# A change to a kernel

A Trainium2 kernel in raw Bass. Each change is traced through the code before it is run; then its result is given, and at the end why.

## The inputs

From the reference program:

~~~python
D_MODEL = 1024
BATCH = 1
SEQ = 256
DEPTH = 2
GRID_W = 64
CTX_LEN = 256
Q_BLOCK = 128
EPS = 1e-6
ROPE_BASE = 10000.0
N_MOD = 6
SC_WIDTH = D_MODEL // 2
SC_IN = 3 * SC_WIDTH
SC_KERNEL = 3
MLA_V = 128
MLA_NOPE = 128
MLA_ROPE = 64
MLA_HEADS = (D_MODEL - SC_WIDTH) // MLA_V
MLA_Q_RANK = 3 * D_MODEL // 8
MLA_KV_RANK = D_MODEL // 4
EVEN_IN = SC_IN + MLA_Q_RANK + MLA_KV_RANK + MLA_ROPE
MLA_SCALE = (MLA_NOPE + MLA_ROPE) ** -0.5
DIFF_WIDTH = 3 * D_MODEL // 4
DIFF_HEAD = 64
DIFF_HEADS = DIFF_WIDTH // (2 * DIFF_HEAD)
DIFF_SCALE = DIFF_HEAD ** -0.5
FNET_WIDTH = D_MODEL - DIFF_WIDTH
FNET_GROUPS = 4
FNET_GROUP_DIM = FNET_WIDTH // FNET_GROUPS
ODD_IN = 3 * DIFF_WIDTH + FNET_WIDTH
D_FF = ((8 * D_MODEL // 3 + 127) // 128) * 128
N_EXPERTS = 8
TOP_K = 2
kernel_name = 'hybrid_diffusion_conv_mla_diffattn_fnet_moe'
_drawn_inputs = setup_inputs
def setup_inputs(seed: int = 0) -> dict:
    key = jax.random.key(seed)
    ks = iter(list(jax.random.split(key, 32)))
    ne, no = (DEPTH + 1) // 2, DEPTH // 2
    D, F, E = D_MODEL, D_FF, N_EXPERTS
    def nrm(shape, std):
        return std * jax.random.normal(next(ks), shape, jnp.float32)
    def gain(shape):
        return 1.0 + nrm(shape, 0.02)
    return {
        'x': nrm((BATCH, SEQ, D), 1.0),
        'c': nrm((BATCH, D), 1.0),
        'ctx': nrm((BATCH, CTX_LEN, D), 1.0),
        'c_ctx': nrm((D,), 1.0),
        'ev_mod_w': nrm((ne, D, N_MOD * D), 0.5 * D ** -0.5),
        'ev_mod_b': nrm((ne, N_MOD * D), 0.02),
        'ev_norm_g': gain((ne, 4, D)),
        'ev_w_in': nrm((ne, D, EVEN_IN), D ** -0.5),
        'ev_conv_w': nrm((ne, SC_KERNEL, SC_WIDTH), SC_KERNEL ** -0.5),
        'ev_q_norm_g': gain((ne, MLA_Q_RANK)),
        'ev_w_uq': nrm((ne, MLA_Q_RANK, MLA_HEADS * (MLA_NOPE + MLA_ROPE)), MLA_Q_RANK ** -0.5),
        'ev_kv_norm_g': gain((ne, MLA_KV_RANK)),
        'ev_w_ukv': nrm((ne, MLA_KV_RANK, MLA_HEADS * (MLA_NOPE + MLA_V)), MLA_KV_RANK ** -0.5),
        'ev_w_out': nrm((ne, D, D), D ** -0.5),
        'ev_ffn_gate': nrm((ne, D, F), D ** -0.5),
        'ev_ffn_up': nrm((ne, D, F), D ** -0.5),
        'ev_ffn_down': nrm((ne, F, D), F ** -0.5),
        'od_mod_w': nrm((no, D, N_MOD * D), 0.5 * D ** -0.5),
        'od_mod_b': nrm((no, N_MOD * D), 0.02),
        'od_norm_g': gain((no, 4, D)),
        'od_w_in': nrm((no, D, ODD_IN), D ** -0.5),
        'od_lambda': nrm((no, 4, DIFF_HEAD), 0.1),
        'od_subln_g': gain((no, 2 * DIFF_HEAD)),
        'od_w_out': nrm((no, D, D), D ** -0.5),
        'od_router': nrm((no, D, E), D ** -0.5),
        'od_exp_gate': nrm((no, E, D, F), D ** -0.5),
        'od_exp_up': nrm((no, E, D, F), D ** -0.5),
        'od_exp_down': nrm((no, E, F, D), F ** -0.5),
    }
def setup_inputs(seed=0):
    import zlib
    import numpy as np
    out = dict(_drawn_inputs(seed))
    spreads = {}
    factors = {'ev_q_norm_g': 4.879, 'ev_kv_norm_g': 7.227, 'od_subln_g': 4.159}
    for name, (base, spread) in spreads.items():
        noise = np.random.default_rng([zlib.crc32(name.encode()), seed]).standard_normal(out[name].shape)
        drawn = base * np.exp(spread * noise) if base else spread * noise
        out[name] = __import__('jax').numpy.asarray(drawn.astype(out[name].dtype))
    for name, factor in factors.items():
        out[name] = (out[name] * factor).astype(out[name].dtype)
    return out
~~~

## The kernel

This version passes the check below. Parts that the changes do not touch are left out, as marked.

~~~python
import math
from contextlib import ExitStack
import concourse.bass as bass
import numpy as np
from concourse import mybir
ALU = mybir.AluOpType
ACT = mybir.ActivationFunctionType
AX = mybir.AxisListType
F32 = mybir.dt.float32
F32R = mybir.dt.float32r
I32 = mybir.dt.int32
P = 128
D = 1024
KD = D // P
TL = 256
T = 512
# ... lines 17 to 21 left out
QR, KVR = 3, 2
# ... lines 23 to 27 left out
PIECE = 2048
N_MOD = 48
MOD_FIRST, MOD_WIN = 8, 18
WIN = 9
# ... lines 32 to 35 left out
JOINT = 4
M_WOUT, M_GU, M_DOWN, M_OIN, M_OOUT, MAIN = 9, 13, 35, 46, 56, 60
MOE_STREAM = 2 + NE * PER_EXPERT + AHEAD
EARLY_SLOTS = 3
OIN_COLUMNS = (0, 1, 2, 9, 3, 4, 5, 6, 7, 8)
SLOTS = 11
SPLITS = 3
def s_win(p):
    return MOD_FIRST + 3 * p
def s_mod(n):
    if n < MOD_FIRST:
        return n
    m = n - MOD_FIRST
    return MOD_FIRST + 3 * (m // 2) + 1 + m % 2 if m < MOD_WIN else MOD_FIRST + WIN + MOD_WIN + m - MOD_WIN
def s_main(i):
    if M_OIN <= i < M_OOUT:
        i = M_OIN + OIN_COLUMNS[i - M_OIN]
    return s_win(i) if i < WIN else S_WOUT + i - WIN
NORM_MODS, ATT_MODS, OUT_MODS, GAP_MODS = 12, 31, 35, 40
# ... lines 55 to 61 stand in the diff
            + mods(GAP_MODS + 6, N_MOD) + main(M_OIN + 4, MAIN))
# ... lines 63 to 68 stand in the diff
               ("qn", QR), ("kvn", KVR), ("subln", 1), ("lam", 4), ("router", 64)):
    VEC[_n] = (_at, _w)
    _at += _w
NVEC = _at
N_E1, N_Q, N_KV, N_EYL, N_EYC, N_E2L, N_E2C, N_EFL, N_EFC, N_O1L, N_O1C, N_OY, N_O2 = range(13)
LATENT, CONTEXT, ALL = (0, TL), (TL, T), (0, T)
NORM_DIM = {N_Q: QR * P, N_KV: KVR * P}
NORM_COLS = {N_EYL: LATENT, N_E2L: LATENT, N_EYC: CONTEXT, N_E2C: CONTEXT, N_EFL: LATENT, N_EFC: CONTEXT, N_O1L: LATENT,
             N_O1C: CONTEXT, N_OY: LATENT, N_O2: LATENT}
NORM_BANK = {N_EYC: 5, N_E2C: 5, N_EFC: 5, N_O1C: 5}
def each(n, count=KD):
    return [(n, k) for k in range(count)]
# ... lines 81 to 83 left out
SQ_ORDER = (each(N_E1) + each(N_Q, QR) + each(N_KV, KVR) + [(EY[h], p) for p, h in OUT_UNITS[:6]] + each(N_E2L)[:6]
            + [(N_EYC, 2)] + each(N_E2L)[6:] + [(N_EYC, 3)] + each(N_E2C) + each(N_EFL) + each(N_EFC)
            + each(N_O1L) + each(N_O1C) + each(N_OY) + each(N_O2))
T_ORDER = (each(N_E1) + each(N_Q, QR) + each(N_KV, KVR) + each(N_EYL)
           + [e for k in range(KD) for e in ((N_E2L, k), (N_EYC, k))] + each(N_E2C)
           + each(N_EFL) + each(N_EFC)[:2] + each(N_O1L) + each(N_EFC)[2:] + each(N_O1C) + each(N_OY))
ROOTS = [N_E1, N_Q, N_KV, N_EYL, N_E2L, N_EYC, N_E2C, N_EFL, N_EFC, N_O1L, N_O1C, N_OY, N_O2]
SQ_AT, T_AT, ROOT_AT = ({e: i for i, e in enumerate(order)} for order in (SQ_ORDER, T_ORDER, ROOTS))
# ... lines 92 to 104 left out
def rinv_free(n):
    lo, hi = NORM_COLS.get(n, ALL)
    older = [p for p in ROOTS[:ROOT_AT[n]] if NORM_COLS.get(p, ALL)[0] < hi and lo < NORM_COLS.get(p, ALL)[1]]
    return max([0] + [i + 1 for e, i in T_AT.items() if e[0] in older])
def sums_free(n):
    older = [ROOT_AT[p] + 1 for p in ROOTS[:ROOT_AT[n]] if bank_of(p) == bank_of(n)]
    return max([0] + older)
EVACS = ([("w", p) for p in range(WIN)] + [("o", u) for u in range(8)] + [("gu", u) for u in range(6)]
         + [("g", m) for m in range(3, NF)] + [("i", p) for p in range(10)] + [("t", p) for p in range(4)])
EVAC_AT = {e: i for i, e in enumerate(EVACS)}
def evac_by(e):
    kind, i = e
    return "dve" if kind in ("g", "gu") or kind == "w" and 2 <= i < 6 else "act"
def evac_banks(e):
    kind, i = e
    if kind in ("o", "gu"):
# ... lines 121 to 128 left out
    for kind, first, count in (("w", 0, WIN), ("g", M_GU, NF), ("i", M_OIN, 10), ("t", M_OOUT, 4)):
# ... lines 130 to 132 left out
    order = []
# ... lines 134 to 148 left out
def build(nc, x_d, vec_d, cst_d, rope_d, dft_d, uq_d, ukv_d, w_d, out_d):
    sent = nc.dram_tensor("sent", (NE * SLOTS_OF, D), F32).ap()
    back = nc.dram_tensor("back", (NE * SLOTS_OF, D), F32).ap()
    with ExitStack() as ctx:
# ... lines 153 to 155 left out
        def sem(name):
            if name not in sems:
                sems[name] = ctx.enter_context(nc.semaphore(name))
            return sems[name]
        ps = ctx.enter_context(nc.psum_tensor("ps", [P, 8, 512], F32))
        raw = sb("raw", [P, SLOTS * PIECE + 2 * (JOINT - 1)])
        wh = sb("wh", [P, SPLITS, PIECE], F32R)
        wl = sb("wl", [P, SPLITS, PIECE], F32R)
        ah = sb("ah", [P, KD, T], F32R)
        al = sb("al", [P, KD, T], F32R)
# ... lines 166 to 168 left out
        cst = sb("cst", [P, 5, P])
# ... lines 170 to 172 left out
        mod0 = sb("mod0", [P, 48, 2])
        mod1 = sb("mod1", [P, 48, 2])
        scl = sb("scl", [P, 2, 4, KD, 2])
# ... lines 176 to 210 left out
        xn = area(8192, KD, T)
# ... lines 212 to 238 left out
        xeh, xel = (a[:, 4:6, :].rearrange("p a b -> p (a b)").rearrange("p (k s) -> p k s", k=KD) for a in (ah, al))
# ... lines 240 to 244 left out
        def vc(name, a=0, b=None):
            o, w = VEC[name]
            return vec[:, o + a:o + (w if b is None else b)]
        router = vc("router").rearrange("p (k e) -> p k e", k=KD)
        lower = vc("mod_b0", 0, 64).rearrange("p (a b) -> p a b", a=NE)
        router_shift, shift_logits = vc("mod_b0", 64, 72), vc("mod_b0", 72, 80)
        diag = sq[:, :, :].rearrange("p a (b c) -> p (a b) c", c=P)
        def eight(at):
            return small[:, at:at + 16].rearrange("p (t e) -> p t e", t=2)
        L, ex, picked, rank = eight(16), eight(32), eight(48), eight(64)
# ... lines 255 to 261 stand in the diff
        sq_ready, ssq_done, root_ready, rinv_ready, t_ready = map(
            sem, ("sq_ready", "ssq_done", "root_ready", "rinv_ready", "t_ready"))
        consts_set = sem("consts_set")
        mod_h, mod_hi, mod_lo, res_done = map(sem, ("mod_h", "mod_hi", "mod_lo", "res_done"))
        mod_used = sem("mod_used")
        cond_ready, modv_ready, scales_ready = map(sem, ("cond_ready", "modv_ready", "scales_ready"))
        SENT = 4
        class Pass:
            def __init__(self, no):
                self.no = no
                self.J = PIECES * no
                self.used = MAIN + PIECES * no
# ... lines 274 to 284 stand in the diff
        def slot(n):
            return raw[:, n * PIECE:(n + 1) * PIECE]
        block = ctx.enter_context(nc.Block())
# ... lines 288 to 298 stand in the diff
                    heads = uq_d.rearrange("p k (h c) -> p k h c", h=HEADS)
                    for k in range(QR):
                        sp.dma_start(uq[:, k, 0:512].rearrange("p (h c) -> p h c", h=HEADS), heads[:, k, :, 0:P]
                                     ).then_inc(sem("uq_loaded"), 16)
                        sp.dma_start(uq[:, k, 512:768].rearrange("p (h c) -> p h c", h=HEADS), heads[:, k, :, P:192]
                                     ).then_inc(sem("uq_loaded"), 16)
                    sp.dma_start(ukv, ukv_d).then_inc(sem("ukv_loaded"), 16)
                if (kind, i) == ("main", M_OIN + 5):
# ... lines 307 to 324 stand in the diff
                    sp.wait_ge(res_done, RES_BEFORE[N_O2])
                if j == SLOTS - 1:
                    sp.wait_ge(sem("tok_f32"), len(tok_parts))
                if j == SLOTS - 2:
                    sp.wait_ge(sem("first_ps"), 2)
                    sp.wait_ge(sem("rows_moved"), 16 * SENT)
                sp.dma_start(slot(j), w_d[S_MOE + j]).then_inc(landed[j], 16)
            def load(J, turns, first):
                with sp.Fori(0, turns) as e:
                    for r in range(PER_EXPERT):
                        sp.wait_ge(w_lo, PER_EXPERT * e + (MAIN + J + r - SLOTS + 1))
                        sp.dma_start(slot((J + r) % SLOTS),
                                     w_d[bass.ds(PER_EXPERT * e + (S_MOE + first + r), 1)].rearrange("o p n -> (o p) n")
                                     ).then_inc(landed[(J + r) % SLOTS], 16)
                for i in range(first + PER_EXPERT * turns, PIECES):
                    J_i = J - first + i
                    sp.wait_ge(w_lo, MAIN + J_i - SLOTS + 1)
                    at = i if i < PIECES - 1 else i + 2
                    sp.dma_start(slot(J_i % SLOTS), w_d[S_MOE + at]).then_inc(landed[J_i % SLOTS], 16)
            load(SLOTS, NE - 1, SLOTS)
            sp.wait_ge(sem("count_ready"), 1)
            most = sp.value_load(cnt[0:1, 0:1], min_val=0, max_val=TL)
            with sp.If(most > P):
                sp.wait_ge(sem("out_ready"), 16)
                load(PIECES, NE - 1, 0)
                sp.wait_ge(sem("out_ready"), 32)
            for n in range(4):
                t, at = n // 2, 4 * (n % 2)
                sp.wait_ge(sem("out_ready"), 4 * n + 4)
                sp.dma_start(out_d[:, at:at + 4, t * P:(t + 1) * P], out_x[:, at:at + 4, t * P:(t + 1) * P]).then_inc(sem("stored"), 16)
            sp.wait_ge(sem("stored"), 16 * 4)
        @block.scalar
        def _(act):
            chain = [0]
            def link(ins):
                chain[0] += 1
                ins.then_inc(sem("act_chain"), 1)
                act.wait_ge(sem("act_chain"), chain[0])
            done = [0]
            def split(upto):
                while done[0] <= min(upto, MAIN - 1):
                    s = done[0]
                    act.wait_ge(*ring_landed("main", s))
                    if s == WIN - 1:
                        act.wait_ge(sem("key_doubled"), 1)
                    if s >= SPLITS:
                        act.wait_ge(w_used, s - SPLITS + 1)
                    for h in range(2):
                        act.activation(wh[:, s % SPLITS, half(h)], slot(ring_slot("main", s))[:, half(h)], ACT.Copy
                                       ).then_inc(w_hi, 1)
                    done[0] += 1
            squared = [0]
            def square(n, k, src):
# ... lines 378 to 382 left out
                W = int(np.prod(src.shape[1:]))
                act.activation(sq[:, j % 2, 0:W], src, ACT.Square).then_inc(sq_ready, 1)
# ... lines 385 to 390 left out
            def root(n):
                cols = cols_of(n)
                assert ROOT_AT[n] == rooted[0]
                rooted[0] += 1
                act.wait_ge(ssq_done, last_sq(n))
                if rinv_free(n):
                    act.wait_ge(t_ready, rinv_free(n))
                act.activation(rinv[:, cols], ps[:, bank_of(n), 0:cols.stop - cols.start], ACT.Ln, bias=eps[:, 0:1],
                               scale=1.0 / NORM_DIM.get(n, D)).then_inc(root_ready, 1)
                act.wait_ge(root_ready, ROOT_AT[n] + 1)
                act.activation(rinv[:, cols], rinv[:, cols], ACT.Exp, scale=-0.5).then_inc(rinv_ready, 1)
            def modulate(n, layer, which, shift, k, b):
                modv = (mod0, mod1)[layer]
                act.wait_ge(t_ready, T_AT[n, k] + 1)
                hs = halves_of(n)
                for i, c in enumerate(hs):
                    act.activation(b[:, i * TL:(i + 1) * TL], b[:, i * TL:(i + 1) * TL], ACT.Identity,
                                   bias=modv[:, shift + k, c:c + 1], scale=scl[:, layer, which, k, c:c + 1]).then_inc(mod_h, 1)
                act.wait_ge(mod_h, MOD_H_BEFORE[n] + len(hs) * (k + 1))
                act.activation(ah[:, k, cols_of(n)], b[:, 0:len(hs) * TL], ACT.Copy).then_inc(mod_hi, 1)
            act.wait_ge(vecs_loaded, 16)
            act.wait_ge(sem("cond_cleared"), 1)
            act.activation(condP[:, 2 * (JOINT - 1):].rearrange("p (k m) -> p k m", k=KD)[:, :, 0:2], vc("cond").rearrange("p (k c) -> p k c", k=KD), ACT.Silu).then_inc(cond_ready, 1)
            act.preload_act_table_set(LN_EXP)
            def rows(q):
                act.wait_ge(mod_used, JOINT * q + JOINT)
                if q >= 2:
                    act.wait_ge(sem("mod_cols"), q - 1)
# ... lines 419 to 435 stand in the diff
                if evac_by(("w", p)) == "dve":
                    continue
                act.wait_ge(w_used, p + 1)
                bank = 2 * (p % 2)
                dst = {0: (b_gate[:, 0, :], b_gate[:, 1, :]), 1: (b_gate[:, 2, :], b_gate[:, 3, :]),
                       6: (zq[:, 0, :], zq[:, 1, :]), 7: (zq[:, 2, :], zkv[:, 0, :]),
                       8: (zkv[:, 1, :], k_pe)}[p]
# ... lines 443 to 445 left out
            squares(N_Q, lambda k: zq[:, k, :], chunks=range(QR))
            squares(N_KV, lambda k: zkv[:, k, :], chunks=range(KVR))
            root(N_Q)
            for c in range(HEADS):
                act.wait_ge(sem("conv_ready"), c + 1)
                act.activation(ah[:, c, :], b_gate[:, c, :], ACT.Copy).then_inc(sem("conv_hi"), 1)
            root(N_KV)
            rows(2)
# ... lines 454 to 495 left out
            def out_unit(u):
                p, h = OUT_UNITS[u]
                if h:
                    act.wait_ge(w_used, M_WOUT + p + 1)
# ... lines 500 to 507 left out
            def gu_half(u):
                m, h = GU_UNITS[u]
                if h:
                    act.wait_ge(w_used, M_GU + m + 1)
# ... lines 512 to 553 left out
            def hidden_hi(f):
                if f >= 2:
                    if f % 2 == 0:
                        act.wait_ge(sem("f_used"), f // 2)
                    else:
                        act.wait_ge(w_used, M_DOWN + (f - 1) // 2)
                act.wait_ge(evac_dve, evacs(hidden_evac(f), "dve"))
                act.activation(sh[:, f % 2, :], hid[:, f, :], ACT.Copy).then_inc(sem("hid_hi"), 1)
            for m in range(3, NF):
# ... lines 563 to 567 left out
                act.wait_ge(w_used, s + 1)
# ... lines 569 to 576 left out
            act.wait_ge(w_used, M_DOWN + NF // 2)
# ... lines 578 to 588 left out
            def project(p):
                act.wait_ge(w_used, M_OIN + p + 1)
# ... lines 591 to 679 left out
            for h in range(DH):
# ... lines 681 to 683 left out
                act.activation(ah[:, h, 0:TL], o_o[:, h, :], ACT.Copy).then_inc(sem("o_hi"), 1)
            def first_split(j):
                act.wait_ge(landed[j], 16 * (early_landings[j] + 1))
                act.wait_ge(w_used, MAIN - SPLITS + j + 1)
                for h in range(2):
                    act.activation(wh[:, j, half(h)], slot(j)[:, half(h)], ACT.Copy).then_inc(w_hi, 1)
            for p in range(4):
# ... lines 691 to 696 left out
                act.wait_ge(w_used, s + 1)
# ... lines 698 to 703 left out
            for k in range(KD):
                squares(N_O2, lambda k: x[:, k, 0:TL], lambda k: act.wait_ge(res_done, 4 * KD + k + 1), chunks=(k,))
                act.activation(scaled_x[:, k, :], x[:, k, 0:TL], ACT.Copy, scale=scl[:, 1, 2, k, 0:1]).then_inc(sem("x_scaled"), 1)
# ... lines 707 to 719 left out
            def gathered(count):
                act.wait_ge(sem("xe_ps"), count)
                act.activation(xeh[:, :, :].rearrange("p a b -> p (a b)"),
                               ps[:, 6:8, :].rearrange("p a b -> p (a b)"), ACT.Copy).then_inc(sem("xe_h"), 1)
            def experts(no):
                at = Pass(no)
                def split_next(e, j):
                    J = at.J + j
                    act.wait_ge(landed[J % SLOTS], 3 * 16 * e + 16 * (early_landings[J % SLOTS] + J // SLOTS + 1))
                    act.wait_ge(w_used, PER_EXPERT * e + at.used + max(j - SPLITS + 1, 0))
                    for h in range(2):
                        act.activation(wh[:, J % SPLITS, piece_half(h)], slot(J % SLOTS)[:, piece_half(h)], ACT.Copy).then_inc(w_hi, 1)
                def silu(g, used):
                    act.wait_ge(w_used, used)
# ... lines 734 to 739 left out
                def result(e, pieces, banks):
                    if banks == 2:
                        act.wait_ge(w_used, PER_EXPERT * e + at.used + 2 + pieces)
# ... lines 743 to 759 left out
                if no:
                    act.wait_ge(w_lo, MAIN + at.J)
# ... lines 762 to 799 left out
        def _(dve):
            chain = [0]
            def link(ins):
                chain[0] += 1
                ins.then_inc(sem("dve_chain"), 1)
                dve.wait_ge(sem("dve_chain"), chain[0])
            done = [0]
            def split(upto):
                while done[0] <= min(upto, MAIN - 1):
                    s = done[0]
                    for h in range(2):
                        dve.wait_ge(w_hi, 2 * s + h + 1)
                        ins = dve.tensor_tensor(wl[:, s % SPLITS, half(h)], slot(ring_slot("main", s))[:, half(h)],
                                                wh[:, s % SPLITS, half(h)].bitcast(F32), ALU.subtract)
                    ins.then_inc(w_lo, 1)
                    done[0] += 1
            def inverse(n):
                dve.wait_ge(rinv_ready, ROOT_AT[n] + 1)
# ... lines 818 to 822 left out
            def normed(n, src, dst, k):
                counted(n, k, dve.tensor_tensor(dst, src, rinv[:, cols_of(n)], ALU.mult))
            def normed_stream(n, k):
                b = tmp[k % 2][:, 0:len(halves_of(n)) * TL]
                if MOD_BEFORE[n] + k >= 2:
                    dve.wait_ge(mod_lo, MOD_BEFORE[n] + max(k - 1, 0))
                normed(n, x[:, k, cols_of(n)], b, k)
            def low(n, k):
                dve.wait_ge(mod_hi, MOD_BEFORE[n] + k + 1)
                dve.tensor_tensor(al[:, k, cols_of(n)], tmp[k % 2][:, 0:len(halves_of(n)) * TL],
                                  ah[:, k, cols_of(n)].bitcast(F32), ALU.subtract).then_inc(mod_lo, 1)
# ... lines 834 to 843 left out
            def residual_add(n, layer, which, k, b):
                dve.wait_ge(t_ready, T_AT[n, k] + 1)
                for i, c in enumerate(halves_of(n)):
                    dve.scalar_tensor_tensor(
                        out=x[:, k, c * TL:(c + 1) * TL], in0=b[:, i * TL:(i + 1) * TL],
                        scalar=scl[:, layer, which, k, c:c + 1], in1=x[:, k, c * TL:(c + 1) * TL],
                        op0=ALU.mult, op1=ALU.add).then_inc(res_done, 1)
            def residual(n, src, layer, which):
                inverse(n)
                W = len(halves_of(n))
# ... lines 854 to 860 left out
            def flat(v):
                return v.rearrange("p a b -> p (a b)")
            def take_modulation(layer, lo, hi):
                split_quads = lambda v: v.rearrange("p (i a m) -> p i a m", a=2, m=4 * JOINT)
                modv = split_quads((mod0, mod1)[layer][:, 2 * lo:2 * hi, :].rearrange("p n s -> p (n s)"))
                bias = split_quads(vc(f"mod_b{layer}", 4 * lo, 4 * hi))
                c0 = 256 + 48 * layer + 2 * lo
                for a in range(2):
                    part = ps[:, 6 + a, c0:c0 + 2 * (hi - lo)].rearrange("p (i m) -> p i m", m=4 * JOINT)
                    link(dve.tensor_tensor(modv[:, :, a, :], part, bias[:, :, a, :], ALU.add))
            def scale_pre(layer, which, chunk):
                modv = (mod0, mod1)[layer]
                return dve.scalar_tensor_tensor(out=flat(scl[:, layer, which, :, :]), in0=flat(modv[:, chunk:chunk + KD, :]),
                                                scalar=1.0, in1=vc(f"norm{layer}", 16 * which, 16 * which + 16),
                                                op0=ALU.add, op1=ALU.mult)
            def scale_post(layer, which, chunk):
                modv = (mod0, mod1)[layer]
                return dve.tensor_tensor(flat(scl[:, layer, which, :, :]), flat(modv[:, chunk:chunk + KD, :]),
                                         vc(f"norm{layer}", 16 * which, 16 * which + 16), ALU.mult)
            dve.memset(condP, 0.0).then_inc(sem("cond_cleared"), 1)
            dve.memset(eps[:, :], EPS).then_inc(consts_set, 1)
            link(dve.memset(flat(area(4096, HEADS * 2, 258)), 0.0))
            dve.wait_ge(vecs_loaded, 16)
            lam = vc("lam").rearrange("p (a b) -> p a b", b=2)
            dve.tensor_tensor(small[0:64, 0:2], lam[0:64, :, 0], lam[0:64, :, 1], ALU.mult).then_inc(sem("lam_prod"), 1)
            dve.wait_ge(sem("cst_loaded"), 16)
            link(dve.tensor_tensor(pick_rows, ident[:, 0:2 * JOINT], ident[:, 32:32 + 2 * JOINT], ALU.add))
            link(dve.tensor_tensor(pick_rows, pick_rows, ident[:, 64:64 + 2 * JOINT], ALU.add))
            dve.tensor_tensor(pick_rows, pick_rows, ident[:, 96:96 + 2 * JOINT], ALU.add).then_inc(sem("pick_ready"), 1)
            dve.wait_ge(sem("lam_exp"), 1)
# ... lines 891 to 907 stand in the diff
                if c == 0:
                    dve.wait_ge(evac_dve, evacs(("w", 8), "dve"))
                    dve.wait_ge(evac_act, evacs(("w", 1), "act"))
                if c >= 2:
                    dve.wait_ge(sem("conv_ready"), c - 1)
                link(dve.tensor_scalar(t, cu[:, c, :, 1:257], w(1), None, ALU.mult))
                for j in (0, 2):
                    link(dve.scalar_tensor_tensor(out=t, in0=cu[:, c, :, j:j + 256], scalar=w(j), in1=t,
                                                  op0=ALU.mult, op1=ALU.add))
                dve.tensor_tensor(b_gate[:, c, :], tmp[c % 2], b_gate[:, c, :], ALU.mult).then_inc(sem("conv_ready"), 1)
            for p in range(WIN + 1):
                if p == WIN:
                    conv(3)
                    break
                split(min(p + 2, WIN - 1))
# ... lines 923 to 926 left out
                dve.wait_ge(w_used, p + 1)
                if p >= 4:
                    dve.wait_ge(evac_dve, p - 3)
                else:
                    dve.wait_ge(mod_lo, KD)
# ... lines 932 to 934 left out
                dve.tensor_tensor(cu[:, p - 2, :, 1:257], ps[:, bank + 1, :].rearrange("p (s t) -> p s t", s=2),
                                  tmp[p % 2].rearrange("p (s t) -> p s t", s=2), ALU.mult).then_inc(evac_dve, 1)
# ... lines 937 to 941 left out
            def conv_lo(c):
                dve.wait_ge(sem("conv_hi"), c + 1)
                dve.tensor_tensor(al[:, c, :], b_gate[:, c, :], ah[:, c, :].bitcast(F32), ALU.subtract).then_inc(sem("conv_lo"), 1)
            dve.wait_ge(w_used, WIN)
# ... lines 946 to 952 left out
            def rotate(dst, turned, w, signal, buf, heads):
# ... lines 954 to 958 left out
                dve.tensor_tensor(dst, dst, t, ALU.add).then_inc(signal, 1)
# ... lines 960 to 966 left out
            def attention(name, units, scale, scaled, out, begun=None):
# ... lines 968 to 970 left out
                for i in range(len(units) + 3):
                    if i < len(units):
# ... lines 973 to 975 left out
                        if nm == 1:
                            src = ps[:, i % 2, 0:n]
                        else:
                            src = ps[:, 2 * ((i + 1) % 2):2 * ((i + 1) % 2) + 2, :]
                        if name == "diff":
                            dve.tensor_reduce(small[:, cols], src, AX.X, ALU.min).then_inc(s_("negmax"), 1)
                        else:
                            link(dve.tensor_reduce(small[:, cols], src, AX.X, ALU.max))
                            dve.tensor_scalar(small[:, cols], small[:, cols], -scale, None, ALU.mult).then_inc(s_("negmax"), 1)
# ... lines 985 to 1005 left out
            dve.wait_ge(sem("mod_cols"), ATT_MODS // JOINT)
            dve.wait_ge(mod_used, ATT_MODS)
# ... lines 1008 to 1010 left out
            scale_post(0, 3, 40).then_inc(scales_ready, 1)
# ... lines 1012 to 1043 left out
            dve.wait_ge(sem("mod_cols"), GAP_MODS // JOINT)
# ... lines 1045 to 1051 left out
            dve.tensor_reduce(router_shift, weighed.rearrange("p k e -> p e k"), AX.X, ALU.add).then_inc(sem("router_shift"), 1)
# ... lines 1053 to 1056 left out
            for m in range(3, NF):
# ... lines 1058 to 1063 left out
                dve.tensor_tensor(hid[:, m, :], tmp[m % 2], ps[:, 2 * (m % 2) + 1, :], ALU.mult).then_inc(evac_dve, 1)
# ... lines 1065 to 1069 left out
            dve.wait_ge(w_used, M_DOWN + NF // 2)
# ... lines 1071 to 1076 left out
            def sub_residual(n, chunks):
                cols = cols_of(n)
                for k in list(chunks) + [None]:
# ... lines 1080 to 1083 left out
                    before = (k if k is not None else chunks[-1] + 1) - 1
# ... lines 1085 to 1101 left out
            dve.wait_ge(sem("mod_cols"), N_MOD // JOINT)
# ... lines 1103 to 1105 left out
            for p in range(OIN_F, OIN):
# ... lines 1107 to 1110 left out
                if p == 7:
                    dve.tensor_tensor(diag, ident[:, None, :].broadcast_to([P, KD, P]),
                                      mod1[:, 24:24 + KD, 0:1].broadcast_to([P, KD, P]), ALU.mult).then_inc(sem("diag_ready"), 1)
# ... lines 1114 to 1118 left out
            def four_low():
                dve.wait_ge(sem("four_hi"), 1)
                dve.tensor_tensor(al[:, 6:8, 0:TL], ps[:, 6, :].rearrange("p (a b) -> p a b", a=2),
                                  ah[:, 6:8, 0:TL].bitcast(F32), ALU.subtract).then_inc(sem("four_lo"), 1)
# ... lines 1123 to 1129 left out
            for h in range(DH + 1):
                if h % 2 == 0 and h < DH:
                    dve.wait_ge(sem("oroot"), h // 2 + 1)
                if h < DH:
                    dve.scalar_tensor_tensor(out=o_o[:, h, :], in0=o_o[:, h, :], scalar=small[:, 8:9],
                                             in1=o_rinv[:, h, :], op0=ALU.mult, op1=ALU.mult).then_inc(sem("o_ready"), 1)
# ... lines 1136 to 1231 left out
            def gathered(count):
                dve.wait_ge(sem("xe_h"), count)
                dve.tensor_tensor(flat(xel[:, :, :]), ps[:, 6:8, :].rearrange("p a b -> p (a b)"), flat(xeh[:, :, :]).bitcast(F32),
                                  ALU.subtract).then_inc(sem("xe_l"), 1)
            def experts(no):
                at = Pass(no)
                def split_next(e, j):
                    J = at.J + j
                    for h in range(2):
                        dve.wait_ge(w_hi, 2 * PER_EXPERT * e + (2 * (MAIN + J) + h + 1))
                        ins = dve.tensor_tensor(wl[:, J % SPLITS, piece_half(h)], slot(J % SLOTS)[:, piece_half(h)],
                                                wh[:, J % SPLITS, piece_half(h)].bitcast(F32), ALU.subtract)
                    ins.then_inc(w_lo, 1)
                def hidden(g, count):
                    dve.wait_ge(sem("moe_silu"), count)
                    gu = ps[:, g % 2, :].rearrange("p (b w c) -> p b w c", b=2, w=2)
                    dve.tensor_tensor(hh(g).rearrange("p (b c) -> p b c", b=2), silu_t(g).rearrange("p (b c) -> p b c", b=2),
                                      gu[:, :, 1, :], ALU.mult).then_inc(sem("moe_hid"), 1)
# ... lines 1250 to 1282 left out
                dve.wait_ge(w_used, at.used + PIECES)
# ... lines 1284 to 1316 left out
        def _(pool):
            pool.wait_ge(*ring_landed("main", WIN - 1))
# ... lines 1319 to 1326 left out
            rows = lambda c: bass.IndirectOffsetOnAxis(ap=rows_of[:, c:c + 1], axis=0)
# ... lines 1328 to 1330 left out
            for c in range(SENT):
                pool.indirect_dma_start(sent[:, :], rows(c), tok[:, c % 2, :], None).then_inc(sem("rows_moved"), 16)
# ... lines 1333 to 1359 left out
            pool.wait_ge(w_lo, MAIN + PIECES - SLOTS + 2)
# ... lines 1361 to 1372 left out
        def _(pe):
            def mm3(out, lh, ll, rh, rl, start, stop):
                pe.matmul(out, lh, rh, start=start, stop=False)
                pe.matmul(out, lh, rl, start=False, stop=False)
                return pe.matmul(out, ll, rh, start=False, stop=stop)
            summed = [0]
            def sum_square(n, k, parts=1, first=None, last=None):
# ... lines 1380 to 1382 left out
                count = {N_Q: QR, N_KV: KVR, N_EYL: 4, N_EYC: 4}.get(n, KD)
                cols = cols_of(n)
                W = cols.stop - cols.start
# ... lines 1386 to 1392 left out
            def sum_squares(n, chunks=range(KD)):
                for k in chunks:
                    sum_square(n, k)
# ... lines 1396 to 1401 left out
            def mod_piece(n):
                q, j = divmod(n, JOINT)
                pe.wait_ge(*ring_landed("mod", n))
                if j == 0 and q >= 2:
                    pe.wait_ge(sem("mod_rows"), q - 1)
                w = slot(ring_slot("mod", n))
                for k in range(KD):
                    at = 32 * (k % 4)
                    mm = pe.matmul(ps[at:at + 32, 6 + q % 2, 0:256], cond_columns(k, j), w[:, k * 256:(k + 1) * 256],
                                   start=(j == 0 and k < 4), stop=(j == JOINT - 1 and k >= 4))
                mm.then_inc(mod_used, 1)
            def mod_cols(q):
                pe.wait_ge(sem("mod_rows"), q + 1)
                at = 256 + 48 * (JOINT * q // MOD_LAYER0) + 4 * JOINT * (q % (MOD_LAYER0 // JOINT) // 2)
                out = ps[:, 6 + q % 2, at:at + 4 * JOINT].rearrange("p (j c s) -> p j c s", c=2, s=2)
                for c in range(2):
                    mm = pe.matmul(out[:, :, c, :], mod_row(q)[:, c * P:(c + 1) * P], pick_rows, start=True, stop=True)
                mm.then_inc(sem("mod_cols"), 1)
            def claim(e):
                older = [max([v for v in EVACS[:EVAC_AT[e]] if b in evac_banks(v)], key=EVAC_AT.get, default=None)
                         for b in evac_banks(e)]
                for who, taken in (("act", evac_act), ("dve", evac_dve)):
                    counts = [evacs(v, who) for v in older if v and evac_by(v) == who]
                    if counts:
                        pe.wait_ge(taken, max(counts))
            def half_piece(s, bank, h, ready=None, between={}):
# ... lines 1428 to 1430 left out
                for n, (c, k) in enumerate(order):
# ... lines 1432 to 1439 left out
                    if n == 2 * KD - 1:
                        mm.then_inc(w_used if h else sem("half_used"), 1)
            def piece(s, W, first=None, widths=(P, P), tokens=False, half_way=None):
                pe.wait_ge(w_lo, s + 1)
                claim(main_evac(s))
                bank = evac_banks(main_evac(s))[0]
                b = s % SPLITS
                if tokens:
                    for t in range(4):
                        if t == 2 and half_way:
                            half_way()
                        for k in range(KD):
                            mm = mm3(ps[:, bank + t // 2, (t % 2) * 256:(t % 2) * 256 + 256],
                                     ah[:, k, t * P:(t + 1) * P], al[:, k, t * P:(t + 1) * P],
                                     wh[:, b, k * 256:(k + 1) * 256], wl[:, b, k * 256:(k + 1) * 256],
                                     k == 0, k == KD - 1)
                else:
                    order = [(c, k) for k in range(KD) for c in range(2)] if first else [(c, k) for c in range(2) for k in range(KD)]
                    for c, k in order:
                        if first and c == 0:
                            first(k)
                        at = k * 256 + c * P
# ... lines 1462 to 1486 stand in the diff
            sum_squares(N_KV, range(KVR))
            for n in range(MOD_FIRST + 2, NORM_MODS):
                mod_piece(n)
            jobs = []
            for h in range(HEADS):
                jobs.append([(uq[:, k, h * P:(h + 1) * P], zq[:, k, :]) for k in range(QR)])
# ... lines 1493 to 1562 left out
            def scores_e(i):
# ... lines 1564 to 1566 left out
                for u in (i, i + 1):
                    h, j, n, k0 = units[u]
                    r = slice(64 * (h % 2), 64 * (h % 2) + 64)
# ... lines 1570 to 1579 left out
                      5: {(0, 4): unit_sum(4)},
                      6: {(0, 2): unit_sum(5), (0, 4): stream_sum(0), (0, 7): stream_sum(1), (1, 2): stream_sum(2),
                          (1, 5): stream_sum(3)},
                      7: {(0, 1): stream_sum(4), (0, 4): stream_sum(5), (0, 7): unit_sum(6), (1, 2): stream_sum(6),
                          (1, 5): stream_sum(7)}}
            for u, (p, h) in enumerate(OUT_UNITS):
                pe.wait_ge(w_lo, M_WOUT + p + 1)
# ... lines 1587 to 1593 stand in the diff
            mod_piece(OUT_MODS)
            mod_piece(OUT_MODS + 1)
            unit_sum(7)()
            filler(OUT_MODS + 2)
            def context_sum(k):
                sum_square(N_E2C, k - 1)
                if k in (1, 3):
                    filler(OUT_MODS + 3 + k // 2)
                if k == 6:
                    mod_cols(9)
            for u, (m, h) in enumerate(GU_UNITS):
                pe.wait_ge(w_lo, M_GU + m + 1)
                claim(("gu", u))
                half_piece(M_GU + m, (8 + u) % 4, h,
                           (lambda k: pe.wait_ge(mod_lo, MOD_BEFORE[(N_E2L, N_E2C)[h]] + k + 1)) if m == 0 else None,
# ... lines 1609 to 1615 left out
            for f in range(NF):
                s = M_DOWN + f // 2
                if f % 2 == 0:
                    pe.wait_ge(w_lo, s + 1)
# ... lines 1620 to 1626 left out
                mm.then_inc(w_used if f % 2 else sem("f_used"), 1)
# ... lines 1628 to 1637 left out
            def turn(t):
                src = q_o[:, 2 * t:2 * t + 2, :] if t < 3 else k_o[:, 2 * t - 6:2 * t - 4, 0:TL]
# ... lines 1640 to 1644 left out
                pe.matmul(ps[:, 4 + (t + 1) % 2, :], rot, src, start=True, stop=True).then_inc(sem("orope_ps"), 1)
            def latent_chunk(k):
                pe.wait_ge(mod_lo, MOD_BEFORE[N_O1L] + k + 1)
# ... lines 1648 to 1652 left out
            def context_chunk(k):
                pe.wait_ge(mod_lo, MOD_BEFORE[N_O1C] + k + 1)
# ... lines 1655 to 1750 left out
            def gather(count):
                pe.wait_ge(sem("came"), 16 * count)
# ... lines 1753 to 1758 left out
            def experts(no):
                at = Pass(no)
                def gate_up(J, g, half, e):
                    b = J % SPLITS
                    pe.wait_ge(w_lo, PER_EXPERT * e + (MAIN + J + 1))
# ... lines 1764 to 1767 left out
                    mm.then_inc(w_used, 1)
                def down(J, g, e, halves=False):
                    b = J % SPLITS
                    pe.wait_ge(w_lo, PER_EXPERT * e + (MAIN + J + 1))
# ... lines 1772 to 1779 left out
                    mm.then_inc(w_used, 1)
                def turn_hidden(g, count):
                    pe.wait_ge(sem("moe_hid"), count)
# ... lines 1783 to 1809 left out
                for half in range(2):
                    if not no:
                        pe.wait_ge(sem("first_xe_h"), half + 1)
                        pe.wait_ge(sem("first_xe_l"), half + 1)
# ... lines 1814 to 1858 left out
def _constants():
    cst = np.zeros((P, 5, P), np.float32)
    r = np.arange(P)
    cst[r, 0, r] = 1.0
# ... lines 1863 to 1887 left out
def kernel(x, c, ctx, c_ctx, ev_mod_w, ev_mod_b, ev_norm_g, ev_w_in, ev_conv_w, ev_q_norm_g, ev_w_uq,
# ... lines 1889 to 1904 left out
    cst, rope, dft = _constants()
# ... lines 1906 to 1910 left out
    order = [w[:, 0:512]]
# ... lines 1912 to 1915 left out
    at = S_WOUT
# ... lines 1917 to 1921 left out
    gate, up, down = A(od_exp_gate)[0], A(od_exp_up)[0], A(od_exp_down)[0]
    pieces = stream[S_MOE:]
    for e in range(NE):
        both = np.stack([gate[e].reshape(D, NF, P), up[e].reshape(D, NF, P)], 2)
        both = both.reshape(2, 4, P, 11, 512).transpose(3, 0, 2, 1, 4).reshape(11, 2, P, PIECE)
        rows = _rows(down[e])
        own = pieces[2 + e * PER_EXPERT:2 + (e + 1) * PER_EXPERT]
        for q, (kind, g, half) in enumerate(ORDER):
# ... lines 1930 to 1946 left out
~~~

## The check

Each version is built for the chip and then run in the instruction-level simulator with its race detector on. The run must end, and the outputs must be finite and agree with the reference within bounds. A version can fail by a data race, a semaphore race, a deadlock, NaN or inf, wrong values, a read of memory that it has not written, or a refusal by the build. The simulator fills memory that was never written with NaN and refuses most reads of bytes that still belong to an earlier tile. The race detector takes semaphore waits and drains, with what follows from them, as order. Queue order serves between TensorE's matmuls and transposes, except in the row-tile case below; on another engine it does not order a compute instruction's write after an earlier compute instruction's read, whatever the distance. It also counts as data races, when nothing orders them, two engines on one PSUM bank and 32-partition quadrant, reads included; two matmuls from different row tiles of one tiling mode into one bank and quadrant; and two Pool instructions in which different Q7 cores both read or both write the same 16 partitions, the cores being counted from each operand's start partition. A wait on an engine's compute instruction covers its earlier compute instructions. Most reads of SBUF or PSUM bytes last written under another tensor's name are refused, padding included.

## Change 1, to the kernel above

~~~diff
--- before.py
+++ after.py
@@ -55,7 +55,7 @@
 def ring_order():
     mods = lambda a, b: [("mod", n) for n in range(a, b)]
     main = lambda a, b: [("main", i) for i in range(a, b)]
-    return (mods(0, MOD_FIRST - 2) + main(0, 1) + mods(MOD_FIRST - 2, MOD_FIRST) + main(1, WIN) + mods(MOD_FIRST, NORM_MODS) + main(M_WOUT, M_WOUT + 3)
+    return (mods(0, JOINT) + main(0, 2) + mods(JOINT, MOD_FIRST) + main(2, WIN) + mods(MOD_FIRST, NORM_MODS) + main(M_WOUT, M_WOUT + 3)
             + mods(NORM_MODS, ATT_MODS) + main(M_WOUT + 3, M_GU) + mods(ATT_MODS, ATT_MODS + 2) + main(M_GU, M_GU + 1)
             + mods(ATT_MODS + 2, OUT_MODS) + main(M_GU + 1, M_GU + 2) + mods(OUT_MODS, GAP_MODS) + main(M_GU + 2, M_OIN + 2)
             + mods(GAP_MODS, GAP_MODS + 5) + main(M_OIN + 2, M_OIN + 3) + mods(GAP_MODS + 5, GAP_MODS + 6) + main(M_OIN + 3, M_OIN + 4)
@@ -63,6 +63,9 @@
 OIN_F, OIN_K, OIN_V, OIN = 3, 4, 7, 10
 RING = ring_order()
 RING_AT = {e: p for p, e in enumerate(RING)}
+FIRST_MODS = (0, 4, 1, 5, 2, 6, 3, 7)
+FIRST_SLOTS = (7, 8, 3, 9, 0, 1, 2, 3, 8, 9)
+RING_SLOT = [FIRST_SLOTS[p] if p < len(FIRST_SLOTS) else (p - len(FIRST_SLOTS) + 2) % EARLY_SLOTS for p in range(len(RING))]
 VEC = {}
 _at = 0
 for _n, _w in (("cond", 16), ("mod_b0", 96), ("mod_b1", 96), ("norm0", 64), ("norm1", 64), ("conv", 12),
@@ -255,7 +258,8 @@
         top, neg_top, ex_sum, tok_rinv, gate_first, gate_last = (small[:, at:at + 2] for at in (10, 12, 14, 80, 82, 84))
         row_max, row_sum, half_eps, out_rinv = (small[:, at:at + 2] for at in (86, 88, 90, 94))
         half_ss = small[:, 16:20]
-        vecs_loaded, x_loaded, even_loaded, odd_loaded = map(sem, ("vecs_loaded", "x_loaded", "even_loaded", "odd_loaded"))
+        vecs_loaded = sem("vecs_loaded")
+        x_loaded = [sem(f"x_loaded{n}") for n in range(2)]
         landed = [sem(f"landed{i}") for i in range(SLOTS)]
         w_hi, w_lo, w_used = map(sem, ("w_hi", "w_lo", "w_used"))
         evac_act, evac_dve = sem("evac_act"), sem("evac_dve")
@@ -274,11 +278,12 @@
                 self.hid = 11 * NE * no
                 self.turned = 11 * NE * no
                 self.done = NE * no
-        early_landings = [len(RING) // EARLY_SLOTS] * EARLY_SLOTS + [0] * (SLOTS - EARLY_SLOTS)
+        early_landings = [RING_SLOT.count(j) for j in range(SLOTS)]
         def ring_slot(kind, i):
-            return RING_AT[kind, i] % EARLY_SLOTS
+            return RING_SLOT[RING_AT[kind, i]]
         def ring_landed(kind, i):
-            return landed[ring_slot(kind, i)], 16 * (RING_AT[kind, i] // EARLY_SLOTS + 1)
+            p = RING_AT[kind, i]
+            return landed[RING_SLOT[p]], 16 * RING_SLOT[:p + 1].count(RING_SLOT[p])
         def half(h):
             return slice(h * (PIECE // 2), (h + 1) * (PIECE // 2))
         piece_half = half
@@ -288,11 +293,10 @@
         @block.sync
         def _(sp):
             sp.dma_start(vec[:, :], vec_d).then_inc(vecs_loaded, 16)
+            sp.dma_start(cst[:, :, :], cst_d).then_inc(sem("cst_loaded"), 16)
+            for n in range(2):
+                sp.dma_start(x[:, 4 * n:4 * n + 4, :], x_d[:, 4 * n:4 * n + 4, :]).then_inc(x_loaded[n], 16)
             for p, (kind, i) in enumerate(RING):
-                if p == 1:
-                    sp.dma_start(cst[:, :, :], cst_d).then_inc(sem("cst_loaded"), 16)
-                if p == EARLY_SLOTS:
-                    sp.dma_start(x[:, :, :], x_d).then_inc(x_loaded, 16)
                 if (kind, i) == ("main", 3):
                     sp.dma_start(rope[:, :, :], rope_d).then_inc(sem("rope_loaded"), 16)
                     sp.wait_ge(mod_lo, KD)
@@ -307,18 +311,19 @@
                     sp.wait_ge(sem("y2_used"), 1)
                     sp.dma_start(dftc, dft_d[:, 0:256]).then_inc(sem("dftc_loaded"), 16)
                     sp.dma_start(dftt, dft_d[:, 256:1280].rearrange("p (a b) -> p a b", a=4)).then_inc(sem("dftt_loaded"), 16)
-                if p >= EARLY_SLOTS:
-                    before, j = RING[p - EARLY_SLOTS]
+                older = [q for q in range(p) if RING_SLOT[q] == RING_SLOT[p]]
+                if older:
+                    before, j = RING[older[-1]]
                     if before == "main":
                         sp.wait_ge(w_lo, j + 1)
                     else:
                         sp.wait_ge(mod_used, j + 1)
-                src = s_main(i) if kind == "main" else s_mod(i)
-                sp.dma_start(slot(p % EARLY_SLOTS), w_d[src]).then_inc(landed[p % EARLY_SLOTS], 16)
+                src = s_main(i) if kind == "main" else s_mod(FIRST_MODS[i] if i < MOD_FIRST else i)
+                sp.dma_start(slot(RING_SLOT[p]), w_d[src]).then_inc(landed[RING_SLOT[p]], 16)
             still_used = (EARLY_SLOTS, SLOTS - 1, SLOTS - 2)
             for j in [j for j in range(SLOTS) if j not in still_used] + list(still_used):
                 if j < EARLY_SLOTS:
-                    sp.wait_ge(w_lo, MAIN - EARLY_SLOTS + j + 1)
+                    sp.wait_ge(w_lo, 1 + max(i for e, (kind, i) in enumerate(RING) if kind == "main" and RING_SLOT[e] == j))
                 if j == EARLY_SLOTS + 1:
                     sp.wait_ge(sem("o_lo"), DH)
                 if j == EARLY_SLOTS:
@@ -419,17 +424,21 @@
                 act.activation(mod_row(q), ps[:, 6 + q % 2, 0:256], ACT.Copy).then_inc(sem("mod_rows"), 1)
             act.wait_ge(sem("lam_sums"), 1)
             act.activation(small[:, 2:4], ps[:, 5, 0:2], ACT.Exp).then_inc(sem("lam_exp"), 1)
-            act.wait_ge(x_loaded, 16)
             for k in range(KD):
+                if k % 4 == 0:
+                    act.wait_ge(x_loaded[k // 4], 16)
                 square(N_E1, k, x[:, k, :])
-                if k == 5:
-                    rows(0)
             act.wait_ge(consts_set, 1)
+            root(N_E1)
+            rows(0)
             split(0)
-            root(N_E1)
-            rows(1)
             act.wait_ge(scales_ready, 1)
             for k in range(KD):
+                if k == 2:
+                    split(1)
+                if k == 4:
+                    rows(1)
+                    act.wait_ge(scales_ready, 2)
                 modulate(N_E1, 0, 0, 0, k, xn[:, k, :])
             for p in range(WIN):
                 split(min(p + 2, WIN - 1))
@@ -891,17 +900,33 @@
             link(dve.tensor_tensor(small[:, 6:7], small[:, 3:4], small[:, 2:3], ALU.subtract))
             link(dve.tensor_scalar(small[:, 7:8], small[:, 6:7], -LAM_INIT, None, ALU.add))
             link(dve.tensor_scalar(small[:, 8:9], vc("subln"), 1.0 - LAM_INIT, None, ALU.mult))
-            split(0)
-            inverse(N_E1)
-            for k in range(KD):
-                if k == 5:
-                    dve.wait_ge(sem("mod_cols"), MOD_FIRST // JOINT)
-                    take_modulation(0, 0, MOD_FIRST)
-                    scale_pre(0, 0, 8).then_inc(scales_ready, 1)
-                normed(N_E1, x[:, k, :], xn[:, k, :], k)
-            for k in range(KD):
+            def first_modulation(q):
+                four = lambda v: v.rearrange("p (a q b m) -> p q b a m", a=2, q=2, m=4)[:, q]
+                dve.wait_ge(sem("mod_cols"), q + 1)
+                link(dve.tensor_tensor(four(flat(mod0[:, 0:16, :])), ps[:, 6 + q, 256:272].rearrange("p (b a m) -> p b a m", b=2, m=4),
+                                       four(vc("mod_b0", 0, 32)), ALU.add))
+                chunks = slice(4 * q, 4 * q + 4)
+                dve.scalar_tensor_tensor(out=flat(scl[:, 0, 0, chunks, :]), in0=flat(mod0[:, 8 + 4 * q:12 + 4 * q, :]), scalar=1.0,
+                                         in1=vc("norm0", 8 * q, 8 * q + 8), op0=ALU.add, op1=ALU.mult).then_inc(scales_ready, 1)
+            def first_low(k):
                 dve.wait_ge(mod_hi, k + 1)
                 dve.tensor_tensor(al[:, k, :], xn[:, k, :], ah[:, k, :].bitcast(F32), ALU.subtract).then_inc(mod_lo, 1)
+            inverse(N_E1)
+            dve.wait_ge(mod_used, 2)
+            for k in range(4):
+                normed(N_E1, x[:, k, :], xn[:, k, :], k)
+            first_modulation(0)
+            split(0)
+            for k in range(4):
+                first_low(k)
+                if k == 1:
+                    split(1)
+            dve.wait_ge(mod_used, 7)
+            for k in range(4, KD):
+                normed(N_E1, x[:, k, :], xn[:, k, :], k)
+            first_modulation(1)
+            for k in range(4, KD):
+                first_low(k)
             def conv(c):
                 t = tmp[c % 2].rearrange("p (s t) -> p s t", s=2)
                 w = lambda j: vc("conv", 4 * j + c, 4 * j + c + 1)
@@ -1462,25 +1487,38 @@
                         mm = mm3(ps[:, bank + c, 0:W], wh[:, b, at:at + P], wl[:, b, at:at + P],
                                  ah[:, k, 0:W], al[:, k, 0:W], k == 0, k == KD - 1)
                 mm.then_inc(w_used, 1)
-            pe.wait_ge(cond_ready, 1)
-            mod_piece(0)
-            mod_piece(1)
             pe.wait_ge(sem("cst_loaded"), 16)
             pe.wait_ge(sem("lam_prod"), 1)
             pe.matmul(ps[:, 5, 0:2], ones[0:64, :], small[0:64, 0:2], start=True, stop=True).then_inc(sem("lam_sums"), 1)
+            sum_squares(N_E1)
+            pe.wait_ge(cond_ready, 1)
             pe.wait_ge(sem("pick_ready"), 1)
             def filler(n):
                 mod_piece(n)
                 if n % JOINT == 1 and n > JOINT:
                     mod_cols(n // JOINT - 1)
-            filler(2)
-            for n in range(3, MOD_FIRST):
-                if n < 7:
-                    sum_squares(N_E1, (2 * n - 6, 2 * n - 5))
-                filler(n)
-            mod_cols(1)
-            for p in range(WIN):
-                piece(p, T, (lambda k: pe.wait_ge(mod_lo, k + 1)) if p == 0 else None)
+            for n in range(JOINT):
+                mod_piece(n)
+            mod_cols(0)
+            for p in range(2):
+                claim(("w", p))
+            for half in range(2):
+                for p in range(2):
+                    pe.wait_ge(w_lo, p + 1)
+                    for k in range(4 * half, 4 * half + 4):
+                        pe.wait_ge(mod_lo, k + 1)
+                        for c in range(2):
+                            at = k * 256 + c * P
+                            mm = mm3(ps[:, 2 * p + c, :], wh[:, p, at:at + P], wl[:, p, at:at + P], ah[:, k, :], al[:, k, :],
+                                     k == 0, k == KD - 1)
+                        if half == 0 and k % 2:
+                            mod_piece(JOINT + 2 * p + k // 2)
+                    if half:
+                        mm.then_inc(w_used, 1)
+                if half == 0:
+                    mod_cols(1)
+            for p in range(2, WIN):
+                piece(p, T)
             sum_squares(N_Q, range(QR))
             mod_piece(MOD_FIRST)
             mod_piece(MOD_FIRST + 1)
@@ -1587,7 +1625,7 @@
                 claim(("o", u))
                 half_piece(M_WOUT + p, u % 4, h, between=beside.get(u, {}))
                 if u == 2:
-                    pe.wait_ge(scales_ready, 2)
+                    pe.wait_ge(scales_ready, 3)
                     mod_piece(ATT_MODS)
                 if 3 <= u <= 5:
                     filler(ATT_MODS + u - 2)
~~~

### Trace

1. The hunks in order.
 - `ring_order`: mods 0-3, main 0-1, mods 4-7, main 2-8, then as before.
 - New tables `FIRST_MODS`, `FIRST_SLOTS`, `RING_SLOT`.
 - `x_loaded` becomes two semaphores; `even_loaded` and `odd_loaded` go.
 - `early_landings`, `ring_slot`, `ring_landed` now come from `RING_SLOT`.
 - SP: `cst` and both halves of `x` load ahead of the ring; the slot-free wait looks up the previous holder; the wait before the expert loads into slots 0-2 is recomputed.
 - ACT: squares, root, `rows(0)`, `split(0)`; then `split(1)` and `rows(1)` inside the modulate loop.
 - DVE: `first_modulation` and `first_low`, by halves of four chunks, touching mod0, scl, xn, al and banks 6/7.
 - PE: sum of squares first, mods 0-3, then w pieces 0 and 1 interleaved by half in banks 0-3, with mods 4-7 between.
 - `scales_ready` 2 becomes 3 at `u == 2`.

2. Slots. Positions 0-9 use slots 7,8,3,9,0,1,2,3,8,9, and from p=10 the slot is (p-8)%3. So main 2 (p=10) is in slot 2, main 3 in slot 0, main 4 in slot 1. Previous holders: mod 5 (slot 3) waits `mod_used` 3 (mod 2 done), mod 6 (slot 8) waits 2, mod 7 (slot 9) waits 4, main 2 waits 5 (mod 4 done), main 3 waits `w_lo` 1. Each is the count of the right holder, because `mod_used` rises in n order on the PE. Landing counts: mod 6 is the second in slot 8, 32; main 2 is the second in slot 2, 32. Each second load is issued only after the first was consumed, so no two loads share a semaphore in flight.

3. Do extra slots 3, 7, 8, 9 upset the expert phase? `early_landings` becomes `RING_SLOT.count(j)`: 2, 1, 2, 2 for these, and `first_split` and `split_next` add it. The ring has 108 entries; p=107 (main 59) is in slot 0, main 57 in slot 1, main 58 in slot 2. The new waits are then `w_lo` 60, 58, 59. Before, the three waits also reached 60 before slot 4 was loaded. Main 59's load waits for main 56, the earlier holder of slot 0, not for an expert load. No cycle arises.

4. Overlays. `area`'s definition is left out, so its base cannot be proved. The printed offsets fit a base of 3*2048: xn, at 8192 with 4096 words, then covers slots 7 and 8, and cu (4096, 2064 words) covers slot 5 and the first 16 words of slot 6 and stops short of 7. Under it xn[0:4] lies on mod 0's slot and xn[4:8] on the slot of mods 1 and 6. `dve.wait_ge(mod_used, 2)` precedes chunks 0-3 and `dve.wait_ge(mod_used, 7)` precedes 4-7; mod 6 is the seventh. The order is closed by those counts. What other views sit in slots 3 and 9 is left out; evacuations come only after `w_used` 1, which follows mod 7 on the PE.

5. Is there a deadlock in the first half? PE: the lam matmul needs `cst_loaded` and `lam_prod`; sums need `sq_ready`; ACT reaches squares after `lam_sums`. PE then runs mods 0-3, `mod_used` 4, and `mod_cols(0)` waits `mod_rows` 1. ACT runs root, then `rows(0)` on `mod_used` 4. DVE gets rinv, writes xn 0-3, waits `mod_cols` 1, gives `scales_ready` 1, then `split(0)`. ACT has issued its own split(0) before waiting on `scales_ready`. ACT modulates 0 and 1, then split(1); DVE does lows 0 and 1, then split(1), in matching order. PE piece 0 consumes k=0..3 with mods 4 and 5 after k=1 and k=3; piece 1 with mods 6 and 7. All their waits (`w_lo` 2, `mod_lo` 4) are met by then.

6. The second half. ACT `rows(1)` comes at k=4 and waits `mod_used` 8; the PE reaches 8 with `mod_lo` 4. DVE passes `mod_used` 7, writes xn 4-7, waits `mod_cols` 2, which PE gives after `mod_rows` 2. DVE gives `scales_ready` 2 before ACT's modulate(4) needs it. PE half 1 waits `mod_lo` 5..8. Pieces 0 and 1 increment `w_used` once each, in order. SP's `mod_lo` KD wait before main 3 needs only loads already issued. This chain ends.

7. PSUM. Could interleaving break accumulation? Groups (p,c) sit in banks 0,1,2,3, one each, start at k=0 and stop at k=7. Mods 4-7 are in bank 7. The Trainium skill's PSUM page says a starting matmul clears the bits of only its own bank and quadrants, so the paused groups keep theirs. `mod_cols(0)` starts in bank 6 after mods 0-3 are finished and read by `rows(0)`; `mod_cols(1)` likewise in bank 7. Bank 6 is read by DVE before the PE writes banks 0-3 and 7; mod 8, the next writer of bank 6, follows PE waits on `mod_lo` that cover that read. Bank 7's read precedes `mod_lo` 5. No conflict.

8. Values. Sources for q=0 are 0,4,1,5: chunks 0-1, 8-9, 2-3, 10-11; for q=1: 4-5, 12-13, 6-7, 14-15. `mod_cols` puts piece j at 256+4j for both q (q//2 = 0). The PSUM view (b a m) has j=2b+a; the mod0 view indexes a*16+q*8+b*4+m, so j=1, q=0 goes to index 16, chunk 8. Correct for every j. scl chunks 4q..4q+3 use mod0 8+4q..12+4q and norm0 8q..8q+8, the old `scale_pre` layout halved. Three free dimensions fit a 3-D pattern; one input is PSUM, one SBUF.

9. Same-engine and neighbour checks. mod0 is written under `link`, so the scl read follows it. ACT reads mod0 and scl after `scales_ready`. `first_low` waits `mod_hi`. Is DVE's read of x ordered after both x loads? ACT waits both, squares all, and rinv follows. eps is covered by `consts_set`. The loop variable `half` becomes local to the PE function; no printed PE line calls `half(...)`, though parts are left out.

10. `scales_ready`: first_modulation gives 2, and the printed `scale_post(0, 3, 40)` gives the third, so the PE wait of 3 keeps its old meaning. Unprinted readers, if any, cannot be judged.

11. The riskiest access is xn's overwriting of the slots that held mods 0, 1 and 6, closed by `mod_used` 2 and 7. No fault follows from the printed lines. The forecast is a pass, with left-out overlays of slots 3 and 9 as residual risk.

Verdict before the run: it passes the check (chance of passing: 82 in 100).

### Result

The version passed the check.

## Why change 1 passed

A near version failed with a data race:

~~~text
RaceCondition: Single-core race (core 0)
WRITE(raw) without proper synchronization with prior op WRITE(raw) that updates landed0 to 544, but this WRITE only waited on landed0 >= 528. Both are SDMA packets (numbered per (queue, engine) ring, over the whole run, in the order their producers registered them): prior is packets on HWDGE queue of SP (qSPDynamicHW) engines 0,1,2,3,4,5,6,7,8,9,10,11,12,13,14,15 (#121 on engine 0); current is packets on HWDGE queue of SP (qSPDynamicHW) engines 0,1,2,3,4,5,6,7,8,9,10,11,12,13,14,15 (#122 on engine 0): same ring (engine 0), but no packet from #121 up to (not including) #122 carries DMB or WB, a [cut]
[cut]
~~~

From that version to this one:

~~~diff
--- before.py
+++ after.py
@@ -324,5 +324,5 @@
             for j in [j for j in range(SLOTS) if j not in still_used] + list(still_used):
                 if j < EARLY_SLOTS:
-                    sp.wait_ge(w_lo, MAIN - EARLY_SLOTS + j + 1)
+                    sp.wait_ge(w_lo, 1 + max(i for e, (kind, i) in enumerate(RING) if kind == "main" and RING_SLOT[e] == j))
                 if j == EARLY_SLOTS + 1:
                     sp.wait_ge(sem("o_lo"), DH)
~~~

`RING_SLOT` gives positions from 10 on the slot (p - 8) % 3. The ring has 48 + 60 = 108 entries, so main 57, 58 and 59, at positions 105 to 107, hold slots 1, 2 and 0. The expert loads that follow overwrite those slots. The passing line waits for `1 + max(i ...)` over each slot's mains: `w_lo` 60, 58, 59 for slots 0, 1, 2.

The near version kept `MAIN - EARLY_SLOTS + j + 1`, which is 58, 59, 60. That suits the kernel before the change, where slot p % 3 put main 57, 58, 59 in slots 0, 1, 2. With the new table, slot 0 is refilled at `w_lo` 58, although main 59 may still have to land there and be split.

The message fits: slot 0 gets 1 + 33 = 34 ring loads, so main 59 lifts `landed0` to 34 × 16 = 544. The refill was ordered only after 528, the landing of main 56. Both are SP queue packets on the same ring, with nothing named between them that orders the writes. The Trainium skill's DMA page likewise says that two DMAs through one engine are not ordered, and that the ordering available is the completion semaphore.

On a chip. No chip run of this version is shown, and a pass in the simulator leaves that open.

The trace in hindsight. Step 3 decided it: it recounted the last holders (main 59 in slot 0, 57 in slot 1, 58 in slot 2) and the waits 60, 58, 59, which are the very values that the near version lacked. It did not say that the old formula would race, and step 11 ranked another access as the riskiest. Step 4 rested on a guessed base for `area`; the pass leaves no failure there in the simulator, without proving the guessed base. Step 10's doubt about unprinted readers of `scales_ready` is settled likewise by the pass.

To carry over. When a change replaces a slot rule such as p % n by a table, recompute for each slot which load holds it last, and check that every wait before its reuse counts that load and not the old rule's.
